# A change to a kernel

A Trainium2 kernel in Tile. Each change is traced through the code before it is run; then its result is given, and at the end why.

## The inputs

From the reference program:

~~~python
D_MODEL = 2048
BATCH = 1
SEQ = 256
DEPTH = 1
N_MIXERS = 2
ATTN_HEAD_DIM = 64
ATTN_Q_HEADS = D_MODEL // ATTN_HEAD_DIM
ATTN_KV_HEADS = 8
ATTN_GROUP = ATTN_Q_HEADS // ATTN_KV_HEADS
WINDOW = 128
ATTN_BLOCK = 128
ROPE_THETA = 10000.0
ATTN_QKV_W = (ATTN_Q_HEADS + 2 * ATTN_KV_HEADS) * ATTN_HEAD_DIM
MLSTM_HEADS = 4
MLSTM_DV = D_MODEL // MLSTM_HEADS
MLSTM_DK = MLSTM_DV // 2
MLSTM_CHUNK = 64
MLSTM_QK_W = MLSTM_HEADS * MLSTM_DK
MLSTM_V_W = MLSTM_HEADS * MLSTM_DV
MLSTM_IN_W = 2 * MLSTM_QK_W + 2 * MLSTM_V_W + 4 * MLSTM_HEADS
D_FF = 4 * D_MODEL
DEEPNORM_ALPHA = (2.0 * DEPTH) ** 0.25
DEEPNORM_BETA = (8.0 * DEPTH) ** -0.25
LN_EPS = 1e-5
HEAD_NORM_EPS = 1e-6
kernel_name = 'hybrid_swa_sink_mlstm_deepnorm_adaln'
~~~

The reference program's inputs, by name, type and shape:

~~~text
x: float32 [1, 256, 2048]
c: float32 [1, 2048]
positions: int32 [1, 256]
attn_w_qkv: float32 [1, 2048, 3072]
attn_b_qkv: float32 [1, 3072]
attn_sink: float32 [1, 32]
attn_w_o: float32 [1, 2048, 2048]
attn_b_o: float32 [1, 2048]
mlstm_w_in: float32 [0, 2048, 6160]
mlstm_b_in: float32 [0, 6160]
mlstm_norm_w: float32 [0, 2048]
mlstm_w_o: float32 [0, 2048, 2048]
mlstm_b_o: float32 [0, 2048]
mod_w: float32 [1, 2048, 12288]
mod_b: float32 [1, 12288]
mlp_w1: float32 [1, 2048, 8192]
mlp_b1: float32 [1, 8192]
mlp_w2: float32 [1, 8192, 2048]
mlp_b2: float32 [1, 2048]
ln_mix_g: float32 [1, 2048]
ln_mix_b: float32 [1, 2048]
ln_mlp_g: float32 [1, 2048]
ln_mlp_b: float32 [1, 2048]
~~~

## The kernel

This version passes the check below. Parts that the changes do not touch are left out, as marked.

~~~python
import math
from contextlib import ExitStack
import numpy as np
import concourse.bass as bass
import concourse.tile as tile
from concourse import mybir
from concourse._compat import with_exitstack
from concourse.masks import make_identity
F32 = mybir.dt.float32
F32R = mybir.dt.float32r
I32 = mybir.dt.int32
AF = mybir.ActivationFunctionType
OP = mybir.AluOpType
AX = mybir.AxisListType
PSUM = bass.MemoryType.PSUM
D = 2048
S = 256
NT = S // 128
NK = D // 128
QKV = 3072
FF = 8192
DH = 64
NH = 32
ALPHA = 2.0 ** 0.25
# ... lines 25 to 34 stand in the diff
FFP = (0, 4, 4, 0)
GMP = 1
CORD = [4, 0, 5, 1, 2, 3]
UNITS = [(k, p) for k in range(NK) for p in range(3)]
RAWS = 5
MORE = 3
NHIGH = 5
NLOW = 5
VECS = 2
def mod_chunks():
    out = []
    for which, sizes, prods in (("m", MIXG, MIXP), ("f", FFG, FFP)):
        k0 = 0
        for nk, p in zip(sizes, prods):
            out += [("w" + which, p, k0, i) for i in range(2 * p)]
            out += [("c" + which, n, k, 0) for k in range(k0 + p, k0 + nk) for n in range(2)]
            k0 += nk
    for which, p in (("m", GMP), ("f", 0)):
        out += [("rg" + which, h, i, 0) for h in range(p) for i in range(8)]
# ... lines 54 to 59 stand in the diff
    nc = tc.nc
    cst = ctx.enter_context(tc.tile_pool(name="cst", bufs=1))
    sml = ctx.enter_context(tc.tile_pool(name="sml", bufs=4))
    raws = ctx.enter_context(tc.tile_pool(name="raws", bufs=RAWS))
    whp = ctx.enter_context(tc.tile_pool(name="whp", bufs=NHIGH))
    wlp = ctx.enter_context(tc.tile_pool(name="wlp", bufs=NLOW))
    gen = ctx.enter_context(tc.tile_pool(name="gen", bufs=20))
    psum = ctx.enter_context(tc.tile_pool(name="psum", bufs=8, space=PSUM))
    def bank(name="pa"):
        return psum.tile([128, 512], F32, name=name, tag="bank")
    dram = ctx.enter_context(tc.tile_pool(name="dram", bufs=1, space=bass.MemoryType.DRAM))
    early = ExitStack()
    ctx.push(early.__exit__)
    raws2 = early.enter_context(tc.tile_pool(name="raws2", bufs=MORE))
    more = []
    def g4b(dt=F32):
        if not more:
            early.close()
            more.append(ctx.enter_context(tc.tile_pool(name="gen2", bufs=2 * MORE)))
        return more[0].tile([128, 1024], dt, tag="g4b", name="g4b")
    def g4(dt=F32):
        return gen.tile([128, 1024], dt, tag="g4", name="g4")
    def f32(x):
        return x.bitcast(F32)
    cT = cst.tile([128, NK], F32, name="cT")
    nc.sync.dma_start(cT, a["cT"])
    pack = cst.tile([128, 274], F32, name="pack")
    nc.scalar.dma_start(pack, a["pack"])
    b1 = pack[:, NK:NK + 64]
# ... lines 89 to 91 left out
    ident = cst.tile([128, 128], F32, name="ident")
    make_identity(nc, ident)
    onesr = g4(F32R)[:, :128]
    nc.vector.memset(ones := g4()[:, :128], 1.0)
    nc.vector.tensor_copy(onesr, ones)
    eps = cst.tile([128, 1], F32, name="eps")
    nc.vector.memset(eps, LN_EPS)
    both = cst.tile([128, 2], F32, name="both")
    nc.gpsimd.memset(both, 0.0)
    for base in (0, -64):
        nc.gpsimd.affine_select(out=both, in_=both, compare_op=OP.not_equal, fill=1.0, base=base,
                                pattern=[[-32, 2]], channel_multiplier=1)
    nsnk = cst.tile([128, NH], F32, name="nsnk")
    nc.vector.tensor_scalar_mul(nsnk, snk, -1.0)
    cact = cst.tile([128, NK], F32, name="cact")
# ... lines 107 to 121 stand in the diff
        nc.gpsimd.affine_select(out=msk[:, 0, 128:], in_=msk[:, 0, 128:], compare_op=OP.is_ge, fill=NEG, base=0,
                                pattern=[[-1, 128]], channel_multiplier=1)
        nc.gpsimd.affine_select(out=msk[:, 1, :128], in_=msk[:, 1, :128], compare_op=OP.is_ge, fill=NEG, base=0,
                                pattern=[[1, 128]], channel_multiplier=-1)
        return msk
    trig = cst.tile([128, 2, 3, NT, 32], F32, name="trig")
    def rotary_tables():
        tmp = g4()
        posf = cst.tile([128, NT], F32, name="posf")
        nc.vector.tensor_copy(posf, posi)
        ang, kk, nang = (v.rearrange("p (t n) -> p t n", t=NT) for v in (tmp[:, :64], tmp[:, 64:128], tmp[:, 128:192]))
        for t in range(NT):
            nc.vector.tensor_scalar(ang[:, t], invf, posf[:, t:t + 1], None, op0=OP.mult)
        magic = 12582912.0
        c1 = 6.28125
        c2 = float((np.array(2 * math.pi - c1, np.float32).view(np.uint32) & np.uint32(0xFFFFF000)).view(np.float32))
        c3 = float(np.float32(2 * math.pi - c1 - c2))
        nc.vector.tensor_scalar(kk, ang, 1.0 / (2 * math.pi), magic, op0=OP.mult, op1=OP.add)
        nc.vector.tensor_scalar_add(kk, kk, -magic)
        yield
        for cc in (c1, c2, c3):
            nc.vector.scalar_tensor_tensor(ang, kk, -cc, ang, op0=OP.mult, op1=OP.add)
        pi = float(np.float32(3.1415925))
        nc.vector.tensor_scalar(ang, ang, pi, -pi, op0=OP.min, op1=OP.max)
        yield
        nc.vector.tensor_scalar_mul(nang, ang, -1.0)
        nc.vector.tensor_tensor(nang, nang, ang, op=OP.min)
        nc.vector.tensor_scalar_add(nang, nang, float(np.float32(math.pi / 2)))
        yield
        nc.scalar.activation(trig[:, 0, 2], ang, AF.Sin)
        nc.scalar.activation(trig[:, 0, 0], nang, AF.Sin)
        yield
        nc.vector.tensor_scalar_mul(trig[:, 0, 1], trig[:, 0, 2], -1.0)
        nc.vector.tensor_scalar_mul(trig[:, 1], trig[:, 0], DH ** -0.5)
        yield
    def bias_rows(src, n):
        m = n // 512
        raw, hl, one, sel = g4(), g4(F32R)[:, :512], g4(), g4(F32R)
        nc.gpsimd.memset(raw[:, :512], 0.0)
        nc.gpsimd.memset(one, 0.0)
        v = one[:, :m * 128].rearrange("p (m n) -> p m n", m=m)
        for p in (0, 32):
            nc.gpsimd.dma_start(raw[p:p + m, :512], src.rearrange("o (m n) -> (o m) n", m=m))
            nc.gpsimd.affine_select(out=v, in_=v, compare_op=OP.not_equal, fill=1.0, base=-p,
                                    pattern=[[-1, m], [0, 128]], channel_multiplier=1)
        def split():
            nc.vector.tensor_copy(hl, raw[:, :512])
            nc.vector.tensor_sub(hl[32:32 + m], raw[32:32 + m, :512], f32(hl[32:32 + m]))
            nc.scalar.copy(sel, one)
        def add(ps, c):
            nc.tensor.matmul(ps, sel[:, c * 128:c * 128 + 128], hl, start=False, stop=True)
        return split, add
    def bias_all(src, b):
# ... lines 175 to 180 stand in the diff
            self.hs, self.ls, self.src = [], [], []
            self.free, self.home, self.used = [raws] * RAWS + [raws2] * MORE, [], 0
            self.of = []
            self.deep = True
            self.at = self.im = 0
            self.nh, self.nl = NHIGH, NLOW
            self.stop = 0
            self.pace = VECS
            self.pin = self.behind = False
            self.prev = None
            self.side = {}
        def plan(self, src, use=None, kept=0):
            self.q.append((src, use, kept))
        def loads(self):
            while len(self.raw) < len(self.q) and self.free:
                if len(self.raw) in self.side:
                    self.side.pop(len(self.raw))()
                self.home.append(self.free.pop(0))
                r = self.home[-1].tile([128, 2048], F32, name="raw")
                nc.sync.dma_start(r, self.q[len(self.raw)][0])
                self.raw.append(r)
        def freed(self, n):
            if self.deep or self.home[n] is raws:
                self.free.append(self.home[n])
        def pinned(self, i):
            if self.pin:
                tc.keep_in_program_order(i)
        def low(self):
            n = len(self.ls)
            r, kept = self.src[n]
            l = (g4, g4b)[kept - 1](F32R) if kept else wlp.tile([128, 1024], F32R, name="wl")
            self.pinned(nc.vector.tensor_sub(l, r, f32(self.hs[n])))
            self.ls.append(l)
            if n % 2:
                self.freed(self.of[n])
        def pump(self, vecs, must=0):
            while len(self.ls) < must or self.at < len(self.q):
                self.loads()
                n = len(self.hs)
                if len(self.ls) < n - 1 and len(self.ls) - self.used < self.nl or len(self.ls) < min(must, n):
                    self.low()
                    continue
                if self.at >= len(self.q) or self.at == self.stop:
                    return
                assert self.at < len(self.raw)
                src, use, kept = self.q[self.at]
                if use is not None:
                    if not vecs and n >= must:
                        return
                    vecs = max(vecs - 1, 0)
                    use(self.raw[self.at])
                    self.at += 1
                    self.freed(self.at - 1)
                    continue
                if n >= must and (n - self.used >= self.nh or kept):
                    return
                h = (g4, g4b)[kept - 1](F32R) if kept else whp.tile([128, 1024], F32R, name="wh")
                s = self.raw[self.at][:, n % 2 * 1024:n % 2 * 1024 + 1024]
                self.pinned(nc.scalar.copy(h, s))
                self.hs.append(h)
# ... lines 241 to 268 stand in the diff
                self.loads()
                if self.q[self.at][1] is None:
                    break
                self.q[self.at][1](self.raw[self.at])
                self.at += 1
                self.freed(self.at - 1)
            self.loads()
    S = Stream()
    class Mod:
        def __init__(self, chunks, width):
            self.chunks = chunks
# ... lines 280 to 282 left out
            self.n = len(chunks)
            self.i = 0
            self.first = True
            self.at = None
        def plan(self, i):
            S.plan(a["mod"][self.chunks[i]], self.step)
        def quad(self, lhsT, rhs, stop):
            w = self.w
            for j in range(4):
                i = nc.tensor.matmul(self.ps[32 * j:32 * j + 32, :w], lhsT[j] if type(lhsT) is list else lhsT,
                                     rhs[j], start=self.first, stop=stop)
                if j == 0:
                    S.pinned(i)
                    if S.behind and S.prev is not None:
                        tc.add_manual_dep(i.ins, S.prev.name, ORDER_ONLY, reason="behind")
            self.first = False
        def step(self, raw):
            w, kc, i = self.w, self.kc, self.i
            if i == 0:
                self.ps = self.at() if self.at else bank("pm")
            r = raw.rearrange("p (k j n) -> p k j n", k=kc // 2 if self.pairs else kc, j=4)
            self.i += 1
            last = self.i == self.n
            for k in range(kc):
                kt = i * kc + k
                if self.pairs:
                    if k % 2 == 0:
                        cols = [cact[:, kt + j // 2:kt + j // 2 + 1].to_broadcast([128, 32]) for j in range(4)]
                        self.quad(cols, [r[:, k // 2, j] for j in range(4)], last and k == kc - 2)
# ... lines 312 to 322 stand in the diff
        def plan(self, i):
            S.plan(a["mod"][self.chunk], self.step)
        def step(self, raw):
            S.pinned(nc.vector.tensor_tensor_reduce(out=raw, in0=raw, in1=cb, scale=1.0, scalar=0.0,
                                                    op0=OP.mult, op1=OP.add, accum_out=self.dst))
    class Group:
        def __init__(self, which, k0, nk, p, mb, dst):
            self.k0, self.nk, self.p, self.mb, self.dst = k0, nk, p, mb, dst
            self.m = Mod([MODS["w" + which, p, k0, i] for i in range(2 * p)], 64 * p) if p else None
            rows = [(self.m, i) for i in range(2 * p)]
            cols = [(Col(MODS["c" + which, n, k, 0], dst[:, n, k:k + 1]), 0)
                    for k in range(k0 + p, k0 + nk) for n in range(2)]
            self.set(rows, cols)
        def set(self, rows, cols):
            self.todo = []
            while rows or cols:
                if rows:
                    self.todo.append(rows.pop(0))
                if cols:
                    self.todo.append(cols.pop(0))
            self.n, self.planned = len(self.todo), 0
        def plan(self, n=1):
            for _ in range(n):
                if self.planned < self.n:
                    m, i = self.todo[self.planned]
                    m.plan(i)
                    self.planned += 1
        def columns(self):
            p, k0 = self.p, self.k0
            if p < self.nk:
                d, b = (v[:, :, k0 + p:k0 + self.nk] for v in (self.dst, self.mb))
                nc.vector.tensor_tensor(d, d, b, op=OP.add)
# ... lines 355 to 361 stand in the diff
            elif p == 2:
                nc.tensor.transpose(pt[:, :128], r[:, :128], ident)
                v = pt[:, :128].rearrange("p (n k q) -> p n k q", n=2, k=2)[:, :, :, 0]
            else:
                for h in range(2):
                    nc.tensor.transpose(pt[:, h * 128:h * 128 + 128], r[:, h * 128:h * 128 + 128], ident)
                v = pt[:, :256].rearrange("p (h j q) -> p j h q", h=2, j=4)[:, :, :, 0]
                for n in range(2):
                    d, b = (u[:, n, k0:k0 + 4].rearrange("p (j h) -> p j h", j=2) for u in (self.dst, self.mb))
# ... lines 371 to 376 stand in the diff
            rows, cols, self.p, self.gb = [], [], p, gb
            self.ms = []
            for h in range(p):
                m = Mod([MODS["rg" + which, h, i, 0] for i in range(8)], 256)
                m.out = lambda m=m, h=h: self.rows(m, h)
                self.ms.append(m)
                rows += [(m, i) for i in range(8)]
            self.col = cst.tile([128, NK], F32, name="col" + which)
            cols = [(Col(MODS["cg" + which, 0, k, 0], self.col[:, k:k + 1]), 0)
                    for k in range(8 * p, NK)]
# ... lines 387 to 393 stand in the diff
            v = pt[:, :256].rearrange("p (x j q) -> p j x q", x=2, j=4)[:, :, :, 0]
            d = self.col[:, 8 * h:8 * h + 8].rearrange("p (j x) -> p j x", j=4)
            b = self.gb[:, 8 * h:8 * h + 8].rearrange("p (j x) -> p j x", j=4)
            nc.vector.tensor_tensor(d, v, b, op=OP.add)
        def spread(self, g):
            d, b = self.col[:, 8 * self.p:], self.gb[:, 8 * self.p:]
            nc.vector.tensor_tensor(d, d, b, op=OP.add)
            pt = bank("pt")
            nc.tensor.matmul(pt[:NK, :128], self.col, ident, start=True, stop=True)
            r = sml.tile([NK, 128], F32, name="grow", bufs=1)
            nc.scalar.copy(r, pt[:NK, :128])
            nc.gpsimd.dma_start(self.row.rearrange("o (k n) -> (o k) n", k=NK), r)
            for h in range(2):
                nc.gpsimd.dma_start(g[h], self.row[:, h * 1024:h * 1024 + 1024].partition_broadcast(128))
            return lambda c: g[c // 2][:, (c % 2) * 512:(c % 2) * 512 + 512]
    def groups(which, sizes, prods, mb, dst):
        out, k0 = [], 0
        for nk, p in zip(sizes, prods):
            out.append(Group(which, k0, nk, p, mb, dst))
            k0 += nk
        return out
    modm = cst.tile([128, 2, NK], F32, name="modm")
    modf = cst.tile([128, 2, NK], F32, name="modf")
    m_mix = groups("m", MIXG, MIXP, modmb, modm)
# ... lines 418 to 437 stand in the diff
        for _ in range(n):
            while lp[0] < len(late) and late[lp[0]].planned == late[lp[0]].n:
                lp[0] += 1
            if lp[0] < len(late):
                late[lp[0]].plan()
    OUTS = [(c, j) for j in range(4) for c in range(4)]
    for n in range(-PRE, OUT_AT + 16):
        plan_late(SLOT_FILL[n + PRE])
        if n == X_AT:
# ... lines 447 to 453 stand in the diff
    W1_FILL = [1, 1, 1, 0, 0, 2, 0, 3, 0, 0, 0, 0, 0, 0, 0, 0]
    W1A = [(kg, fq) for p in ((0, 1), (2, 3)) for q in ((0, 1), (2, 3)) for kg in p for fq in q]
    for n, (kg, fq) in enumerate(W1A):
        left = [m.n - m.planned for m in m_ff]
        for _ in range(max(W1_FILL[n], left[2] if n == 6 else 0, left[2] + left[3] if n == 8 else 0)):
            m_ff[2 if m_ff[2].planned < m_ff[2].n else 3].plan()
        S.plan(a["w1a"][kg, fq])
    NF = FF // 128 // BLK
    for blk in range(BLK):
        for f in range(NF):
            if blk:
                if blk == 1 and f % 2:
                    if f == 1:
                        first_gf = len(S.q)
                    m_gf.plan()
                S.plan(a["w1b"][(blk - 1) * NF + f])
        for c in range(4):
            for kg in range(4):
                if blk == 1 and kg % 2:
                    m_gf.plan()
                S.plan(a["w2"][blk, c, kg], None, max(kg - 1, 0) if blk == BLK - 1 and c == 3 else 0)
    acc, xts, held, xs = {}, {}, {}, []
# ... lines 476 to 505 stand in the diff
        if new:
            acc[c] = (g4b if late_tiles else g4)()
        for t in range(NT):
            bq(pss[t], c)
            add_part(pss[t], t, c, new)
    def banks():
        return [bank() for _ in range(NT)]
    sums = [banks() for _ in range(3)]
# ... lines 514 to 552 stand in the diff
            S.pinned(nc.scalar.copy(d, ps))
        else:
            S.pinned(nc.vector.tensor_add(d, d, ps))
    def qkv(g, p):
        hh, hl = held[g]
        wh, wl = S.main()
        c = CORD[p]
        pss = half.pop(c, None) or banks()
        for k2 in (0, 2):
# ... lines 562 to 568 stand in the diff
        if g < 3:
            half[c] = pss
        else:
            evict(c, pss)
    def run(gen, mid=()):
        next(gen)
        for f in mid:
            f()
        for _ in gen:
            pass
    def idle(n):
        ps = bank()
        for _ in range(n):
            tc.keep_in_program_order(nc.tensor.matmul(
                ps, onesr, onesr[:, None, :].to_broadcast([128, 4, 128]), start=True, stop=True))
# ... lines 584 to 623 stand in the diff
        A, B = acc[c], (g4b if late_tiles else g4)()
        Av = A.rearrange("p (t h d) -> p t h d", t=NT, h=8)
        Bv = B.rearrange("p (t h d) -> p t h d", t=NT, h=8)
        def tab(n):
            return trig[:, which, n, :, None, :].to_broadcast([128, NT, 8, 32])
        halves = [slice(0, 32), slice(32, 64)]
        for x in range(2):
            nc.vector.tensor_tensor(Bv[:, :, :, halves[x]], Av[:, :, :, halves[1 - x]], tab(1 + x), op=OP.mult)
        yield A
        for x in range(2):
            nc.vector.tensor_tensor(Av[:, :, :, halves[x]], Av[:, :, :, halves[x]], tab(0), op=OP.mult)
        yield A
        nc.vector.tensor_add(A, A, B)
        yield A
    def whole(gen):
        for A in gen:
            pass
        return A
    def heads_T(A):
        out = g4()
        for pr in range(2):
            pt = bank("pt")
            for i in range(2):
                for t in range(NT):
                    c = t * 512 + (pr * 2 + i) * 128
                    nc.tensor.transpose(pt[:, i * 256 + t * 128:i * 256 + t * 128 + 128], A[:, c:c + 128], ident)
            nc.scalar.copy(out[:, pr * 512:pr * 512 + 512], pt)
        return out
    qA, qT, PS, PP, PT, oT, ys = {}, {}, {}, {}, {}, {}, {}
    def scores(n):
        j, t, rp = n // 4, n // 2 % 2, n % 2
        hs = slice((2 * j + rp) * 4, (2 * j + rp) * 4 + 4)
        pss = [bank() for _ in range(2)]
# ... lines 657 to 674 left out
        for i in range(2):
            for s in range(2):
                r = 2 * s + i
                nc.scalar.activation(P[:, r * 256:r * 256 + 256], P[:, r * 256:r * 256 + 256], AF.Exp, scale=-1.0,
                                     bias=nm[:, r:r + 1], accum_out=sm[:, r:r + 1])
# ... lines 680 to 693 left out
    def probs_T(n):
        P = PP.pop(n)
        pT = g4()
        for kt in range(NT):
            pt = bank("pt")
# ... lines 699 to 721 left out
        nc.vector.tensor_tensor(tmp, ps, gt(c), op=OP.mult)
# ... lines 723 to 738 left out
    sc = []
# ... lines 740 to 750 left out
    def project(c, j):
        pss = [bank() for _ in range(NT)]
        last = j == 3 and c == 3
        wh, wl = S.main()
# ... lines 755 to 781 left out
        for t, ps in enumerate(pss):
# ... lines 783 to 789 left out
            if j == 3:
                z = part(xs, t, c)
                nc.vector.tensor_mul(y, y, g1(c))
                nc.vector.scalar_tensor_tensor(z, z, ALPHA, y, op0=OP.mult, op1=OP.add)
                nc.vector.bn_stats(st[t][:, c], z)
    def project_0(c):
        for t in range(NT):
            y, z = part(ys, t, c), part(xs, t, c)
            nc.vector.tensor_mul(y, y, g1(c))
            nc.vector.scalar_tensor_tensor(z, z, ALPHA, y, op0=OP.mult, op1=OP.add)
    a2 = cst.tile([128, NK], F32, name="a2")
    b2 = cst.tile([128, NK], F32, name="b2")
    def ff_columns(g):
        m_ff[g].columns()
        s = slice(4 * g, 4 * g + 4)
        scf, shf = modf[:, 0], modf[:, 1]
        nc.vector.tensor_mul(a2[:, s], lnT[:, 0, s], scf[:, s])
        nc.vector.tensor_mul(b2[:, s], lnT[:, 1, s], scf[:, s])
        nc.vector.tensor_add(b2[:, s], b2[:, s], shf[:, s])
    S.nh, S.nl = NHIGH, NLOW
    kA = whole(rope(4, 0))
    run(qkv(*LATE[0]))
    qA[0] = whole(rope(0, 1))
# ... lines 813 to 820 stand in the diff
            out.append(lambda: probs_T(n - 1))
        if n < 16:
            out.append(lambda: normalise(n))
        return out
    todo = []
    S.behind = True
    for n in range(OUT_AT + 16):
        j, i = n // 4, n % 4
        if n < 16:
            scores(n)
        for f in todo:
            f()
        todo = []
# ... lines 834 to 842 stand in the diff
        mid = mids(n)
        if j < 3:
            if i == 2:
                turn = rope(j + 1, 1)
                mid += [lambda: next(turn), lambda: next(turn)]
            if i == 3:
                mid.append(lambda: qA.__setitem__(j + 1, next(turn)))
                mid.append(lambda: qT.__setitem__(j + 1, heads_T(qA[j + 1])))
        next(w, None)
        for f in mid:
            f()
        next(w, None)
        if 0 < n <= 16 and n % 2 == 0:
            todo.append(values(n - 1))
        if n == 13:
            g1 = m_gm.spread([g4(), g4()])
            st = [sml.tile([128, 4, 6], F32, name=f"st{t}", bufs=2) for t in range(NT)]
# ... lines 860 to 863 left out
    def ff_input(g):
        both, hf = [g4(F32R), g4(F32R)], g4()
        for kp in range(2):
            pt = bank("pt")
# ... lines 868 to 872 left out
            for i in range(2):
                k = 4 * g + 2 * kp + i
                s = slice((2 * kp + i) * 256, (2 * kp + i) * 256 + 256)
                hh, hl = (both[kp][:, i * 512 + x * 256:i * 512 + x * 256 + 256] for x in range(2))
                nc.scalar.activation(hh, pt[:, i * 256:i * 256 + 256], AF.Identity,
                                     scale=a2[:, k:k + 1], bias=b2[:, k:k + 1])
                if i:
                    nc.scalar.activation(hf[:, s], pt[:, i * 256:i * 256 + 256], AF.Identity,
                                         scale=a2[:, k:k + 1], bias=b2[:, k:k + 1])
# ... lines 882 to 915 left out
    for n, (kg, fq) in enumerate(W1A):
# ... lines 917 to 919 left out
        wh, wl = S.main()
        for fp in range(2):
# ... lines 922 to 924 left out
            for fi in range(2):
                o = ps[:, fi * 256:fi * 256 + 256]
                for k in range(4):
                    w = (fp * 2 + fi) * 4 + k
                    hb = ff_in(4 * kg + k)
                    hh, hl = hb[:, :256], hb[:, 256:]
                    new, end = kg % 2 == 0 and fi + k == 0, kg % 2 == 1 and fi == 1 and k == 3
# ... lines 932 to 943 left out
    def ff_hidden(blk):
        nonlocal g2
        us = []
        for f in range(NF):
# ... lines 948 to 950 left out
            wh, wl = S.main()
# ... lines 952 to 962 left out
    def ff_mm(ps, us, kg, t, w, start, stop, ks=range(4)):
        wh, wl = w
# ... lines 965 to 969 left out
    def ff_out(blk, us, c):
        pss = [bank() for _ in range(NT)]
# ... lines 972 to 980 left out
    S.stop = first_gf
# ... lines 982 to 999 left out
        S.stop = 0
# ... lines 1001 to 1013 left out
    for c in range(3):
        pss = ff_out(blk, us, c)
        base(c + 1)
        for t, ps in enumerate(pss):
# ... lines 1018 to 1020 left out
        ps = bank()
# ... lines 1022 to 1036 left out
def _layout(i):
# ... lines 1038 to 1040 left out
    mw, mb = f(i["mod_w"])[0], f(i["mod_b"])[0]
# ... lines 1042 to 1048 left out
    def chunk(kind, p, k, j):
        which = kind[-1]
        sc, sh, g = (sc_m, sh_m, g_m) if which == "m" else (sc_f, sh_f, g_f)
# ... lines 1052 to 1067 left out
    turned = np.arange(QKV)
    turned[:D] = turned[:D].reshape(4, 2, 4, DH).transpose(0, 2, 1, 3).reshape(D)
    wq = f(i["attn_w_qkv"])[0][:, turned].reshape(NK, 128, 6, 512)[:, :, CORD]
# ... lines 1071 to 1108 left out
~~~

## The check

Each version is built for the chip and then run in the instruction-level simulator with its race detector on. The run must end, and the outputs must be finite and agree with the reference within bounds. A version can fail by a data race, a semaphore race, a deadlock, NaN or inf, wrong values, a read of memory that it has not written, or a refusal by the build. The simulator fills memory that was never written with NaN and refuses most reads of bytes that still belong to an earlier tile. Tile gives a tile its slot at its first write; tiles of one tag take their slots in the order in which the code first writes them, while other ready work may be reordered; a deadlock over slots is found when the kernel is built. The race detector takes semaphore waits and drains, with what follows from them, as order. Queue order serves between TensorE's matmuls and transposes, except in the row-tile case below; on another engine it does not order a compute instruction's write after an earlier compute instruction's read, whatever the distance. It also counts as data races, when nothing orders them, two engines on one PSUM bank and 32-partition quadrant, reads included; two matmuls from different row tiles of one tiling mode into one bank and quadrant; and two Pool instructions in which different Q7 cores both read or both write the same 16 partitions, the cores being counted from each operand's start partition. A wait on an engine's compute instruction covers its earlier compute instructions. Most reads of SBUF or PSUM bytes last written under another tensor's name are refused, padding included.

## Change 1, to the kernel above

~~~diff
--- before.py
+++ after.py
@@ -25,10 +25,10 @@
 LN_EPS = 1e-5
 NEG = -1.0e30
 BLK = 4
-PRE = 4
+PRE = 2
 OUT_AT = 5
-X_AT = 15
-SLOT_FILL = (1, 1, 1, 1, 2, 1, 2, 2, 1, 2, 2, 1, 2, 2, 1, 2, 2, 1, 2, 2, 1, 2, 0, 0, 0)
+X_AT = 12
+SLOT_FILL = (1, 1, 2, 2, 2, 2, 3, 2, 1, 2, 2, 1, 2, 2, 1, 2, 2, 1, 2, 1, 0, 0, 0)
 MIXG = (1,) * 16
 MIXP = tuple(int(k < 4 or k % 2) for k in range(16))
 FFG = (4, 4, 4, 4)
@@ -54,6 +54,94 @@
         out += [("cg" + which, 0, k, 0) for k in range(8 * p, NK)]
     return {c: i for i, c in enumerate(out)}
 MODS = mod_chunks()
+SEQ = [(0, [1, 2]), (1, [3]), (2, []), ((0, 3), [4]), ((0, 4), [5]), (3, [6]), (4, [7]), (5, []),
+       ((1, 3), [8]), ((1, 4), [9]), (6, [10]), (7, [11]), (8, []), ((2, 3), [12]), ((2, 4), [13]),
+       (9, [14]), (10, [15]), (11, [])]
+XK = {0: 2, 2: 2, 4: 4, 8: 4, 12: 4}
+def first_loads():
+    out = [("m", 0, 0), ("m", 0, 1)]
+    for n, ks in SEQ:
+        out.append(("w", n))
+        out += [("m", k, i) for k in ks for i in range(2)]
+    return out
+def first_order():
+    cost = dict(gP=1.1, gD=2.37, r=.27, c=.3, a=.16, H=.55, T=.42, S=.42, h=1.0, l=1.18, u=1.37, e=.6, sp=.85, cp=.6)
+    ops = {}
+    def op(key, eng, after, rank, kind=None):
+        ops[key] = eng, cost[kind or key[0]], after, rank
+    for k in range(NK):
+        g0, g1 = ("g", k, 0), ("g", k, 1)
+        if MIXP[k]:
+            op(g0, "PE", [("m", k, 0)], 0, "gP")
+            op(g1, "PE", [("m", k, 1), g0], 0, "gP")
+            op(("r", k), "ACT", [g1], 0)
+            op(("c", k), "PE", [("r", k)], 0)
+            op(("a", k), "DVE", [("c", k)], 0)
+        else:
+            for i, g in enumerate((g0, g1)):
+                op(g, "DVE", [("m", k, i), ("cp", 3)], 2, "gD")
+            op(("a", k), "DVE", [g0, g1], 0)
+        op(("H", k), "ACT", [("a", k)], 0)
+        op(("T", k), "DVE", [("a", k)], 1)
+        op(("S", k), "DVE", [("H", k), ("T", k)], 0)
+    halves, last, freed = [], {}, []
+    for n, _ in SEQ:
+        q = type(n) is tuple
+        for x in range(2):
+            h, l = ("h", n, x), ("l", n, x)
+            op(h, "ACT", [("w", n)] + [("h",) + v for v in halves[-1:]], 1)
+            op(l, "DVE", [h] + [("l",) + v for v in halves[-1:]], 1)
+            if len(halves) >= NHIGH:
+                ops[h][2].append(freed[len(halves) - NHIGH])
+            if len(halves) >= NLOW:
+                ops[l][2].append(freed[len(halves) - NLOW])
+            halves.append((n, x))
+            freed.append(("u", n, 2 + x if q else 2 * x + 1))
+        for i in range(4):
+            ks = range(4 * n[0], 4 * n[0] + 4) if q else [UNITS[4 * n + i][0]]
+            after = [("l", n, i % 2 if q else i // 2)] + [("S", k) for k in ks] + last.get(q, [])
+            if q and i % 2 == 0:
+                after += last.get("e", [])
+            op(("u", n, i), "PE", after, 3)
+            last[q] = [("u", n, i)]
+            if q and i % 2:
+                op(("e", n, i // 2), "DVE" if n[0] else "ACT", [("u", n, i)], 1)
+                last["e"] = [("e", n, i // 2)]
+    for i in range(4):
+        op(("sp", i), "PE", [("cp", i - 1)] if i else [("u", SEQ[0][0], 1)], 4)
+        op(("cp", i), "ACT", [("sp", i)], 0)
+    loads = first_loads()
+    frees = {("g",) + v[1:] if v[0] == "m" else ("l", v[1], 1) for v in loads}
+    land, done, engine, slots, out, at = {}, {}, dict(PE=0.0, ACT=0.0, DVE=0.0), [0.0] * (RAWS + MORE), [], 4.6
+    ranks = {k: i for i, k in enumerate(ops)}
+    while ops:
+        while len(land) < len(loads) and slots:
+            v = loads[len(land)]
+            d = 2.47 * (1 + XK.get(v[1], 0) / 4 * (v[0] == "m" and v[2] == 0 and v[1] > 0))
+            at = max(at, slots.pop(0) + 2.6) + d
+            land[v] = at + .1
+        best = None
+        for key, (eng, d, after, rank) in ops.items():
+            t = engine[eng]
+            for x in after:
+                if x in done:
+                    e, end = done[x]
+                    t = max(t, end + (0 if e == eng else .35 if e == "PE" else .15))
+                elif x in land:
+                    t = max(t, land[x])
+                else:
+                    break
+            else:
+                if best is None or (round(t, 2), rank, ranks[key]) < best[0]:
+                    best = (round(t, 2), rank, ranks[key]), key, t
+        _, key, t = best
+        eng, d, _, _ = ops.pop(key)
+        engine[eng] = t + d
+        done[key] = eng, t + d
+        out.append((t, len(out), key))
+        if key in frees:
+            slots.append(t + d)
+    return [key for _, _, key in sorted(out)]
 ORDER_ONLY = mybir.DependencyInfo(mybir.DependencyClass.NoSync, mybir.DependencyReason.DATA)
 @with_exitstack
 def hybrid_kernel(ctx: ExitStack, tc: tile.TileContext, a, out: bass.AP):
@@ -107,15 +195,6 @@
     nc.scalar.activation(cact, cT, AF.Silu)
     for v in (modmb[:, 0], modfb[:, 0], gateb):
         nc.vector.tensor_scalar_add(v, v, 1.0)
-    cb = cst.tile([128, D], F32, name="cb")
-    def spread():
-        for c in range(4):
-            ps = bank()
-            for k in range(4):
-                kt = 4 * c + k
-                nc.tensor.matmul(ps[:, k * 128:k * 128 + 128], cact[:, kt:kt + 1].to_broadcast([128, 128]), ident,
-                                 start=True, stop=True)
-            nc.scalar.copy(cb[:, c * 512:c * 512 + 512], ps)
     def masks():
         msk = cst.tile([128, NT, NT * 128], F32, name="msk")
         nc.gpsimd.memset(msk, 0.0)
@@ -175,6 +254,7 @@
         for h in range(2):
             nc.gpsimd.dma_start(b[h], src[:, h * 1024:h * 1024 + 1024].partition_broadcast(128))
         return lambda c: b[c // 2][:, (c % 2) * 512:(c % 2) * 512 + 512]
+    cb = cst.tile([128, D], F32, name="cb")
     class Stream:
         def __init__(self):
             self.q, self.raw = [], []
@@ -241,28 +321,32 @@
                 self.src.append((s, kept))
                 self.of.append(self.at)
                 self.at += n % 2
-        def half(self):
-            self.loads()
+        def half(self, at):
             n = len(self.hs)
-            assert self.q[self.at][1] is None and self.at < len(self.raw)
             h = whp.tile([128, 1024], F32R, name="wh")
-            s = self.raw[self.at][:, n % 2 * 1024:n % 2 * 1024 + 1024]
+            s = self.raw[at][:, n % 2 * 1024:n % 2 * 1024 + 1024]
             self.pinned(nc.scalar.copy(h, s))
             self.hs.append(h)
             self.src.append((s, 0))
-            self.of.append(self.at)
-            self.at += n % 2
+            self.of.append(at)
+        def take(self, at):
+            self.q[at][1](self.raw[at])
+            self.freed(at)
+        def passed(self, loads, chunks):
+            self.at, self.im, self.used = loads, chunks, 2 * chunks
         def main(self):
             i = self.im
             self.pump(self.pace, 2 * i + 2)
             self.im += 1
+            return self.halves(i)
+        def halves(self, i):
             h, l = self.hs[2 * i:2 * i + 2], self.ls[2 * i:2 * i + 2]
             def at(x):
                 return lambda k, n=512: x[k * n // 1024][:, k * n % 1024:k * n % 1024 + n]
             return at(h), at(l)
         def done(self, go=True):
             self.used += 1
-            if go and not self.pin:
+            if go:
                 self.pump(self.pace)
         def vecs(self, n):
             for _ in range(n):
@@ -312,11 +396,11 @@
                 else:
                     self.quad(cact[:, kt:kt + 1].to_broadcast([128, 32]), [r[:, k, j] for j in range(4)],
                               last and k == kc - 1)
-            if last:
-                self.r = sml.tile([128, 256], F32, name="mrow", bufs=1)
+            if last and not self.at:
                 self.out()
         def out(self):
-            nc.scalar.copy(self.r[:, :self.w], self.ps[:, :self.w])
+            self.r = sml.tile([128, 256], F32, name="mrow", bufs=1)
+            S.pinned(nc.scalar.copy(self.r[:, :self.w], self.ps[:, :self.w]))
     class Col:
         def __init__(self, chunk, dst):
             self.chunk, self.dst = chunk, dst
@@ -355,7 +439,7 @@
             if not p:
                 return
             r = self.m.r
-            pt = self.m.ps[:, 128:130] if self.m.at else bank("pt")
+            pt = bank("pt")
             if self.m.pairs:
                 nc.tensor.matmul(pt[:, :2], r[:, :128], both, start=True, stop=True)
                 v = pt[:, :2].rearrange("p (n k) -> p n k", n=2)
@@ -371,6 +455,14 @@
                     nc.vector.tensor_tensor(d, v[:, 2 * n:2 * n + 2], b, op=OP.add)
                 return
             nc.vector.tensor_tensor(self.dst[:, :, k0:k0 + p], v, self.mb[:, :, k0:k0 + p], op=OP.add)
+        def turned(self):
+            self.pt = self.m.ps[:, 128:130]
+            S.pinned(nc.tensor.matmul(self.pt, self.m.r[:, :128], both, start=True, stop=True))
+        def added(self):
+            k = slice(self.k0, self.k0 + 1)
+            d, b = self.dst[:, :, k], self.mb[:, :, k]
+            v = self.pt.rearrange("p (n k) -> p n k", n=2) if self.p else d
+            S.pinned(nc.vector.tensor_tensor(d, v, b, op=OP.add))
     class Gate(Group):
         def __init__(self, which, p, gb):
             self.row = dram.tile([1, D], F32, name="row" + which)
@@ -387,7 +479,7 @@
             self.set(rows, cols)
         def rows(self, m, h):
             pt = bank("pt")
-            r = m.r
+            r = sml.tile([128, 256], F32, name="mrow", bufs=1)
             nc.scalar.copy(r, m.ps[:, :256])
             for x in range(2):
                 nc.tensor.transpose(pt[:, x * 128:x * 128 + 128], r[:, x * 128:x * 128 + 128], ident)
@@ -418,20 +510,18 @@
     m_ff = groups("f", FFG, FFP, modfb, modf)
     m_gm = Gate("m", GMP, gateb[:, 0])
     m_gf = Gate("f", 0, gateb[:, 1])
-    LATE = [(3, 3)] + [(g, p) for p in (4, 5) for g in range(4)]
+    LATE = [(3, 3), (3, 4)] + [(g, 5) for g in range(4)]
     wq = lambda g, p: S.plan(a["wqkv"][12 + (p - 3) * 4 + g])
-    SEQ = [(0, [1]), (1, [2, 3]), (2, [4]), ((0, 3), [5]), (3, [6]), (4, [7]), (5, [8]), ((1, 3), [9]),
-           (6, [10]), (7, [11]), (8, [12]), ((2, 3), [13]), (9, [14]), (10, [15]), (11, [])]
-    m_mix[0].plan(2)
-    for n, ks in SEQ:
-        if type(n) is tuple:
-            wq(*n)
+    FIRST = first_loads()
+    for v in FIRST:
+        if v[0] == "m":
+            if v[1] in XK and v[1] and v[2] == 0:
+                S.side[len(S.q)] = lambda k=v[1]: load_x(k)
+            m_mix[v[1]].plan()
+        elif type(v[1]) is tuple:
+            wq(*v[1])
         else:
-            S.plan(a["wqkv"][n])
-        for k in ks:
-            if k in (2, 4, 8, 12):
-                S.side[len(S.q)] = lambda k=k: load_x({2: 1, 4: 2, 8: 3, 12: 4}[k])
-            m_mix[k].plan(2)
+            S.plan(a["wqkv"][v[1]])
     late = [m_gm] + m_ff[:3]
     lp = [0]
     def plan_late(n):
@@ -447,7 +537,7 @@
             S.side[len(S.q)] = lambda: load_rows()
         if n + PRE < len(LATE):
             wq(*LATE[n + PRE])
-        else:
+        elif n >= OUT_AT:
             S.plan(a["wo"][OUTS[n - OUT_AT]])
     S.stop = len(S.q)
     plan_late(4)
@@ -476,30 +566,35 @@
     def part(tiles, t, c):
         return tiles[c][:, t * 512:t * 512 + 512]
     def mm3(ps, xh, xl, wh, wl, start, stop):
-        nc.tensor.matmul(ps, xh, wh, start=start, stop=False)
+        S.pinned(nc.tensor.matmul(ps, xh, wh, start=start, stop=False))
         nc.tensor.matmul(ps, xh, wl, start=False, stop=False)
         S.prev = nc.tensor.matmul(ps, xl, wh, start=False, stop=stop).ins
-    XK = [(0, 2), (2, 2), (4, 4), (8, 4), (12, 4)]
-    def load_x(n):
-        k0, nk = XK[n]
+    def load_x(k0):
+        nk = XK[k0]
         xt = g4()
-        (nc.sync if n else nc.scalar).dma_start(xt[:, :nk * 256].rearrange("p (k t) -> p k t", k=nk),
-                                                a["xT"][:, k0:k0 + nk])
+        (nc.sync if k0 else nc.scalar).dma_start(xt[:, :nk * 256].rearrange("p (k t) -> p k t", k=nk),
+                                                 a["xT"][:, k0:k0 + nk])
         for k in range(nk):
             xts[k0 + k] = xt[:, k * 256:k * 256 + 256]
     def load_rows():
         for c in range(4):
             xs.append(g4())
             nc.sync.dma_start(xs[c].rearrange("p (t n) -> p t n", t=NT), a["x"][:, :, c * 512:c * 512 + 512])
-    def modulated(k):
-        m_mix[k].columns()
-        if k % 4 == 0:
+    def part_of(k, x):
+        if k // 4 not in held:
             held[k // 4] = g4(F32R), g4(F32R)
-        hh, hl = (v[:, k % 4 * 256:k % 4 * 256 + 256] for v in held[k // 4])
-        xt, sc, sh = xts.pop(k), modm[:, 0, k:k + 1], modm[:, 1, k:k + 1]
-        tc.keep_in_program_order(nc.scalar.activation(hh, xt, AF.Identity, scale=sc, bias=sh))
-        tc.keep_in_program_order(nc.vector.tensor_scalar(xt, xt, sc, sh, op0=OP.mult, op1=OP.add))
-        tc.keep_in_program_order(nc.vector.tensor_sub(hl, xt, f32(hh)))
+        return held[k // 4][x][:, k % 4 * 256:k % 4 * 256 + 256]
+    def modulated(x, k):
+        sc, sh = modm[:, 0, k:k + 1], modm[:, 1, k:k + 1]
+        if x == "H":
+            S.pinned(nc.scalar.activation(part_of(k, 0), xts[k], AF.Identity, scale=sc, bias=sh))
+        elif x == "T":
+            full[k] = sml.tile([128, 512], F32, name="xm", tag="t2", bufs=3)[:, :256]
+            S.pinned(nc.vector.tensor_scalar(full[k], xts[k], sc, sh, op0=OP.mult, op1=OP.add))
+        else:
+            S.pinned(nc.vector.tensor_sub(part_of(k, 1), full.pop(k), f32(part_of(k, 0))))
+            xts.pop(k)
+    full = {}
     half = {}
     def evict(c, pss):
         new = c not in acc
@@ -514,39 +609,36 @@
     gv = bank("gv")
     for k, m in enumerate(m_mix):
         if m.m is not None:
-            m.m.at = lambda k=k: gv[:, k % 4 // 2 * 256:k % 4 // 2 * 256 + 256] if MIXP[k] else None
-    def units(n):
-        wh, wl = S.main()
-        for i in range(4):
-            k, p = UNITS[4 * n + i]
-            hh, hl = held[k // 4]
-            for t in range(NT):
-                s = slice(k % 4 * 256 + t * 128, k % 4 * 256 + t * 128 + 128)
-                mm3(sums[p][t], hh[:, s], hl[:, s], wh(i), wl(i), k == 0, False)
-            if k == NK - 1:
-                evict(CORD[p], sums[p])
-            if i % 2:
-                S.done()
-            yield
+            m.m.at = lambda k=k: gv[:, k // 2 % 2 * 256:k // 2 % 2 * 256 + 256]
+    def unit(wh, wl, n, i):
+        k, p = UNITS[4 * n + i]
+        hh, hl = held[k // 4]
+        for t in range(NT):
+            s = slice(k % 4 * 256 + t * 128, k % 4 * 256 + t * 128 + 128)
+            mm3(sums[p][t], hh[:, s], hl[:, s], wh(i), wl(i), k == 0, False)
+        if k == NK - 1:
+            evict(CORD[p], sums[p])
+    quarter_of = {}
+    def quarter(wh, wl, g, p, i):
+        hh, hl = held[g]
+        t = i // 2
+        if i % 2 == 0:
+            quarter_of[g, p, t] = bank()
+        for k in (i % 2 * 2, i % 2 * 2 + 1):
+            s = slice(k * 256 + t * 128, k * 256 + t * 128 + 128)
+            mm3(quarter_of[g, p, t], hh[:, s], hl[:, s], wh(k), wl(k), k == 0, k == 3)
+    def spread(c):
+        if c == 0:
+            spread_to.append(bank())
+        ps = spread_to[0]
+        for k in range(4):
+            kt = 4 * c + k
+            i = nc.tensor.matmul(ps[:, k * 128:k * 128 + 128], cact[:, kt:kt + 1].to_broadcast([128, 128]), ident,
+                                 start=True, stop=True)
+            if k == 0:
+                S.pinned(i)
+    spread_to = []
     late_tiles = []
-    def quarters(g, p):
-        hh, hl = held[g]
-        wh, wl = S.main()
-        c = CORD[p]
-        if g == 0:
-            acc[c] = g4()
-        for t in range(NT):
-            ps = bank()
-            for k2 in (0, 2):
-                for k in (k2, k2 + 1):
-                    s = slice(k * 256 + t * 128, k * 256 + t * 128 + 128)
-                    mm3(ps, hh[:, s], hl[:, s], wh(k), wl(k), k == 0, k == 3)
-                if k2:
-                    add_part(ps, t, c, g == 0)
-                    if t:
-                        S.done()
-                        S.done()
-                yield
     def add_part(ps, t, c, new):
         d = acc[c][:, t * 512:t * 512 + 512]
         if new:
@@ -562,7 +654,7 @@
             for t in range(NT):
                 for k in (k2, k2 + 1):
                     s = slice(k * 256 + t * 128, k * 256 + t * 128 + 128)
-                    mm3(pss[t], hh[:, s], hl[:, s], wh(k), wl(k), g + k == 0 or p == 3 and k == 0, False)
+                    mm3(pss[t], hh[:, s], hl[:, s], wh(k), wl(k), k == 0 and (g == 0 or p < 5), False)
             S.done()
             if k2 == 0:
                 yield
@@ -584,40 +676,53 @@
     load_x(0)
     split_bias, bq = bias_rows(a["bqkv"], QKV)
     msk = masks()
+    for _ in rotary_tables():
+        pass
     S.pin = True
     idle(12)
-    S.vecs(1)
-    idle(5)
-    S.vecs(1)
-    idle(2)
-    modulated(0)
-    idle(4)
-    S.nh, S.nl = 5, 4
-    S.pace = 0
-    tables = rotary_tables()
-    for i, (n, ks) in enumerate(SEQ):
-        u, ms = (quarters(*n) if type(n) is tuple else units(n)), list(ks)
-        for x in ("uuhuhllu", "ugughumhllu", "ugugmgughumhll")[len(ms)]:
-            if i == len(SEQ) - 1 and x in "hl":
-                continue
-            if x == "u":
-                next(u)
-            elif x == "g":
-                S.vecs(1)
-            elif x == "h":
-                S.half()
-            elif x == "l":
-                S.low()
+    S.loads()
+    nth = {n: i for i, (n, _) in enumerate(SEQ)}
+    load_of = {v: i for i, v in enumerate(FIRST)}
+    for op, *v in first_order():
+        if op == "g":
+            k, i = v
+            S.take(load_of["m", k, i])
+            if k == 0:
+                idle((5, 2)[i])
+        elif op == "r":
+            m_mix[v[0]].m.out()
+        elif op == "c":
+            m_mix[v[0]].turned()
+            if v[0] == 0:
+                idle(4)
+        elif op == "a":
+            m_mix[v[0]].added()
+        elif op in "HTS":
+            modulated(op, v[0])
+            if op == "S" and v[0] == 1:
+                split_bias()
+        elif op == "h":
+            S.half(load_of["w", v[0]])
+        elif op == "l":
+            S.low()
+        elif op == "u":
+            n, i = v
+            w = S.halves(nth[n])
+            if type(n) is tuple:
+                quarter(*w, *n, i)
             else:
-                modulated(ms.pop(0))
-        for _ in u:
-            pass
-        if i == 1:
-            spread()
-        if i == 4:
-            split_bias()
-        if 6 <= i < 11:
-            next(tables)
+                unit(*w, n, i)
+        elif op == "e":
+            (g, p), t = v
+            if g == 0 and t == 0:
+                acc[CORD[p]] = g4()
+            add_part(quarter_of.pop((g, p, t)), t, CORD[p], g == 0)
+        elif op == "sp":
+            spread(v[0])
+        elif op == "cp":
+            S.pinned(nc.scalar.copy(cb[:, v[0] * 512:v[0] * 512 + 512], spread_to[0]))
+        S.loads()
+    S.passed(len(FIRST), len(SEQ))
     S.pin = S.deep = False
     S.pace = VECS
     def rope(c, which):
@@ -813,8 +918,7 @@
     kT = []
     run(qkv(*LATE[1]), [lambda: kT.append(heads_T(kA))])
     kT = kT[0]
-    run(qkv(*LATE[2]), [lambda: qT.__setitem__(0, heads_T(qA[0]))])
-    run(qkv(*LATE[3]))
+    qT[0] = heads_T(qA[0])
     def mids(n):
         out = []
         if 0 < n <= 16:
@@ -834,9 +938,10 @@
         if n == 3:
             assert all(h is raws for h in S.home[S.at:]), "an early buffer is still in use"
             late_tiles.append(1)
-        if n < OUT_AT:
+        w = iter(())
+        if n + PRE < len(LATE):
             w = qkv(*LATE[n + PRE])
-        else:
+        elif n >= OUT_AT:
             if n == OUT_AT:
                 bo = bias_all(a["bo"], [g4b(), g4b()])
             w = project(*OUTS[n - OUT_AT])
~~~

### Trace

**1. The diff, hunk by hunk.**
- Constants: `PRE` 4→2, `X_AT` 15→12, shorter `SLOT_FILL`.
- New `SEQ`, `XK`, `first_loads`, `first_order`. The last is a host-side list scheduler over PE, ACT and DVE that fixes the emission order of the first phase.
- `cb` moves. The old `spread` took a new bank for each of its four parts.
- `Stream`: `half(at)` and `take` index by load, `passed` and `halves` are new, and `done` loses its pin test.
- `Mod`/`Group`/`Gate`: row copy, turning matmul and add become separate ops (`out`, `turned`, `added`) on bank `gv`.
- `LATE` and the plan loops: (3,4) and (g,5) remain late, and `wo` is planned from `OUT_AT`.
- `modulated` splits into H, T and S, with a temporary of tag `t2`, bufs=3.
- `units`/`quarters` become `unit`/`quarter`. `quarter_of` holds a bank across three ops, and `spread_to` holds one bank across eight ops.
- The main loop emits `first_order()`. Later, (3,4) joins the accumulated heads and `w` may be empty.

**2. Late queue.** LATE has 6 entries; `LATE[0]` and `LATE[1]` run before the loop, n=0..3 run `LATE[2..5]`, and n=4 has no `w`. The plan loop runs n=-2..20, which is 23 trips. `SLOT_FILL` holds 23 numbers. At n=4, `n + PRE`=6 and n<5, so nothing is planned and `iter(())` consumes nothing. This closes.

**3. Accumulation bits in `gv`.** `turned` issues a matmul with `start=True` into `ps[:, 128:130]`. The Trainium skill's PSUM page says such a matmul clears the written bits of the whole bank over its quadrants. Can c(k) fall between g(k+1,0) and g(k+1,1)? The only adjacent pair of PE groups in the load order is 1→2. The schedule is needed for that, so it is run by hand.

**4. `first_order`, loads.** `at` starts at 4.6 and there are 8 free slots. Landings: m00 7.17, m01 9.64, w0 12.11, m10 14.58, m11 17.05, m20 20.755 (d = 2.47·1.5), m21 23.225, w1 25.695. Slots freed early then give m30 28.165, m31 30.635, w2 33.105, w(0,3) 35.575, m40 40.515, m41 42.985.

**5. `first_order`, engines up to k=2.**
- PE g00 7.17–8.27, g01 9.64–10.74. ACT r0 11.09–11.36. PE c0 11.51–11.81. a0 12.16–12.32.
- ACT h(0,0) 12.11–13.11, H0 to 13.66, h(0,1) to 14.66. DVE l(0,0) 13.26–14.44, S0 to 14.86, l(0,1) to 16.04.
- PE g10 14.58–15.68, u(0,0) to 17.05, g11 to 18.15 (rank 0 wins the tie), u(0,1) to 19.52. c1, ready at 18.92, runs 19.52–19.82; u(0,2) to 21.19; g20 to 22.29.

So c1 precedes g20. All later PE groups have at least one more load between them, at least 4.94 apart, and c(k) precedes g(k+1,0) on ties by index. The question of step 3 closes for k=1, and for 2→3 in the next step.

**6. `first_order`, spread parts.** `sp` has rank 4, below every `u` (rank 3).
- PE u(0,3) 22.29–23.66 (S1 is ready at 21.75), g21 to 24.76. Nothing else is ready, so sp0 runs 24.76–25.61, then c2 25.61–25.91.
- ACT h(1,0) 25.695–26.695, H2 to 27.245, cp0 to 27.845, h(1,1) to 28.845.
- sp1 is ready at 27.995. u(1,0) waits for l(1,0) until 28.175 and g30 for 28.165. So sp1 runs 27.995–28.845, then g30 to 29.945, after c2.
- cp1 runs 29.195–29.795, so sp2 is ready at 29.945.

**7. Does sp2 get the PE before the first quarter?** From 29.945 on:
- 29.945: u(1,0) is ready since 28.175, rank 3, and beats sp2. It runs to 31.315.
- g31 to 32.415; u(1,1) to 33.785; c3 (ready 33.185) to 34.085.
- u(1,2) to 35.455 and u(1,3) to 36.825. Their l(1,1) ended near 30.2.
- u(2,0) to 38.195. h(2,0) is 33.105–34.105 and l(2,0) 34.255–35.435, so it was ready.
- u(2,1) to 39.565. H3 is 35.105–35.655 and S3 ends 36.275. u(2,2) to 40.935 and u(2,3) to 42.305; l(2,1) ended 37.455.
- u((0,3),0): h is 35.655–36.655 and l 37.455–38.635, so it is ready at about 38.8. The `freed` entries it needs, u(0,3) for this half and u(1,1) for the next, are done. No earlier `e` exists.

At 42.305 both it and sp2 have t=42.305, and rank 3 wins. u((0,3),1) follows to 45.045. Only then, while u((0,3),2) waits for its `e`, does sp2 run. The quarter was ready about 3.5 before it was chosen, so rounding does not change this. Emission order: sp0, cp0, sp1, cp1, …, u((0,3),0), u((0,3),1), …, sp2.

**8. Banks at that point.** The pool has `bufs=8` under tag `bank`. `sums = [banks() for _ in range(3)]` is 6 banks, all written by u(0,2) and live until `if k == NK - 1: evict`. `gv` is the seventh, used by products up to k=15. The `idle` banks are finished. `spread(0)` does `spread_to.append(bank())`, the eighth. It is read last by cp3, through `nc.scalar.copy(cb[:, ...], spread_to[0])`, so no release can come before cp3.

`quarter` at i=0 does `quarter_of[g, p, t] = bank()`, a ninth live tile. Its first write waits for a release. Neither the sums nor `gv` can release: their last users come far later in the code. The spread bank needs sp2, cp2, sp3 and cp3.

**9. Can sp2 be moved ahead of the quarter?** `mm3` has `S.pinned(nc.tensor.matmul(ps, xh, wh, ...))`, and `spread` pins its first matmul with `if k == 0: S.pinned(i)`. `S.pin = True` holds throughout, so `tc.keep_in_program_order` keeps sp2 behind the quarter's matmul. The quarter waits for the slot, the slot for cp3, cp3 for sp3 and sp2, and sp2 for the quarter: a cycle. The old form took a separate bank for each spread part and emitted all four at one place, so no spread bank stayed live across a quarter.

**10. Remaining places.** `full[k]` is written by T before S reads it. H and S both go through `part_of`, so whichever comes first makes both tiles of the pair. DVE chunks for even k≥4 depend on `("cp", 3)`, so `cb` is complete before its first read in emission order. The other users of tag `t2` are left out; nothing rests on them.

**11. Weighing.** The accumulation-bit hazard closes by the order found in steps 5 and 6. The bank cycle rests on host-computed emission order and pinned instructions, so it holds on every schedule. It should be met while the kernel is built, before any value exists. The forecast is a deadlock over PSUM slots.

Verdict before the run: it deadlocks (chance of passing: 6 in 100).

### Result

The version deadlocked.

~~~text
DeadlockException: Deadlock detected!
Tile pa_524 (needed by I-525, InstMatmult from kernel.py::569) is waiting for a slot of tag 'bank' of pool 'psum' (bufs=8); all of that tag's slots are held by gv_125, pa_119, pa_120, pa_121, pa_122, pa_123, pa_124, pa_378.
Tile raw_559 (needed by I-560, InstDMACopy from kernel.py::280) is waiting for a slot of tag 'raw' (without tag= or offset=, a tile's tag is its name) of pool 'raws2' (bufs=3); all of that tag's slots are held by raw_352, raw_376, raw_422.
Tile raw_577 (needed by I-578, InstDMACopy from kernel.py::280) is waiting for a slot of tag 'raw' (without tag= or offset=, a tile's tag is its name) of pool 'raws' (bufs=5); all of that tag's slots are held by raw_311, raw_418, raw_447, raw_483, raw_503.
If the tiles on a line above must be live at the same time, raise bufs= for their tag or give some of them another tag.
  line 1210, in kernel: with tile.TileContext(nc) as tc:
~~~

## Trying a fix

Steps 7 to 9 found this fault: `pa_524` is the first quarter's bank, `pa_119` to `pa_124` are `sums`, `gv_125` is `gv` and `pa_378` is the spread bank. The `raw` lines of `raws2` and `raws` follow from the blocked stream. A repair must put cp3 before the first quarter.

~~~diff
--- before.py
+++ after.py
@@ -102,5 +102,5 @@
             after = [("l", n, i % 2 if q else i // 2)] + [("S", k) for k in ks] + last.get(q, [])
             if q and i % 2 == 0:
-                after += last.get("e", [])
+                after += last.get("e", [("cp", 3)])
             op(("u", n, i), "PE", after, 3)
             last[q] = [("u", n, i)]
~~~

The first quarter now waits for `("cp", 3)`; later ones follow it through `last["e"]`. The spread bank can therefore be released before a quarter takes the eighth slot. No new cycle arises in `first_order`, since the spread parts need only u(0,1) and each other. The shifted order might disturb the `gv` bits or the early-buffer assertion; landings at least 4.94 apart leave the first some room. A second fault in slots hidden behind this one is the larger risk. Chance of passing: 72 in 100.

The patched version passed the check.

The run confirms that ordering the first quarter after cp3 removes the deadlock and that no second fault was hidden; the patched version was not run on a chip. It cures the fault. The try's "A repair must put cp3 before the first quarter" may be too strong: a bank for each spread part, as before the change, would also avoid holding one across the quarter, though no run tried it.

## Why change 1 failed

The rule: Tile writes the tiles of one tag first in code order, and pinned work cannot move, so when all of a tag's slots are held, the release of at least one of them must need nothing that is kept behind the first write of the tile that waits for a slot. `first_order` did not count the live banks: `sp` had rank 4, `u` rank 3, and the first quarter did not wait for `cp`. Before the change, `if i == 1: spread()` emitted all four parts together, ahead of any quarter.

On a chip. The build stops while the instructions are being ordered, so no program exists and nothing reaches a chip.

The trace in hindsight. The forecast before the first run was right. Steps 8 and 9 decided it: seven long-lived banks, the spread bank as eighth, a quarter's bank as ninth, and pinned matmuls that forbid reordering. The message's list of holders agrees with that count. The times in steps 4 to 7 are computed by hand and printed by no run. That the waiting tile belongs to the first quarter is likely, not printed: the message names only a matmul from `kernel.py::569`, by the diff's line numbers the first one in `mm3`. Step 10 left the other users of tag `t2` open, and no run settles them alone. Step 2's "nothing is planned" at n=4 holds only for `wq` and `wo`: `plan_late(SLOT_FILL[n + PRE])` is called there with 3.

Step 7 is false in part. It has l(2,0) on DVE until 35.435, so a3 cannot start before that and H3 cannot start at 35.105. By the printed code h((0,3),0) takes ACT at 35.575, H3 ends at 37.125, l((0,3),0) goes before S3 on DVE, and S3 ends at 38.795. Then u(2,1), which needs S3, is not ready when u(2,0) ends at 38.195, and sp2 runs there, before the first quarter. The quarter is chosen at 43.155 over sp3, which has been ready since 40.145. So the operations left behind the quarter are sp3 and cp3, and steps 8 and 9 are wrong to place sp2 and cp2 there. The cycle stands, since the bank is held until cp3, and the patched version waits for exactly that copy.

To carry over. When a change computes the emission order of pinned operations that share a full PSUM tag, count the live banks at each new `bank()`, and where all are held, check that at least one of them can be released without any operation that is kept behind the one that takes the next.
